# A change to a kernel

A Trainium2 kernel in Tile for eight cores. Each change is traced through the code before it is run; then its result is given, and at the end why.

## The inputs

From the reference program:

~~~python
D_MODEL = 1024
BATCH = 1
SEQ = 512
DEPTH = 2
HEAD_DIM = 64
N_EVEN = (DEPTH + 1) // 2
N_ODD = DEPTH // 2
NORM_EPS = 1e-6
D_FF = ((8 * D_MODEL // 3 + 255) // 256) * 256
POOL_WINDOWS = (2, 4, 8, 16)
POOL_GROUPS = len(POOL_WINDOWS)
POOL_WIDTH = D_MODEL // 4
POOL_GC = POOL_WIDTH // POOL_GROUPS
ATTN_Q_HEADS = (3 * D_MODEL // 4) // HEAD_DIM
ATTN_KV_HEADS = ATTN_Q_HEADS // 3
GQA_GROUP = ATTN_Q_HEADS // ATTN_KV_HEADS
WINDOW = 128
ATTN_BLOCK = 128
ROPE_THETA = 10000.0
EVEN_IN = POOL_WIDTH + (ATTN_Q_HEADS + 2 * ATTN_KV_HEADS) * HEAD_DIM
EVEN_MIX = POOL_WIDTH + ATTN_Q_HEADS * HEAD_DIM
CONV_CH = D_MODEL // 2
CONV_K = 31
SSM_INNER = D_MODEL
SSM_HEAD_DIM = 64
SSM_HEADS = SSM_INNER // SSM_HEAD_DIM
SSM_GROUPS = 4
SSM_STATE = 128
SSM_CONV = 4
SSM_CHUNK = 128
SSM_XBC = SSM_INNER + 2 * SSM_GROUPS * SSM_STATE
ODD_IN = 2 * CONV_CH + SSM_INNER + SSM_XBC + 2 * SSM_HEADS
ODD_MIX = CONV_CH + SSM_INNER
~~~

The reference program's inputs, by name, type and shape, before any split over the cores:

~~~text
x: bfloat16 [1, 512, 1024]
norm_w: bfloat16 [2, 6, 1024]
ffn_w_gate: bfloat16 [2, 2, 1024, 2816]
ffn_w_up: bfloat16 [2, 2, 1024, 2816]
ffn_w_down: bfloat16 [2, 2, 2816, 1024]
ev_w_in: bfloat16 [1, 1024, 1536]
ev_pool_w: bfloat16 [1, 4, 64, 64]
ev_pool_scale: bfloat16 [1, 256]
ev_sink: bfloat16 [1, 12]
ev_w_out: bfloat16 [1, 1024, 1024]
od_w_in: bfloat16 [1, 1024, 4128]
cv_dw_w: bfloat16 [1, 31, 512]
cv_dw_b: bfloat16 [1, 512]
cv_ln_g: bfloat16 [1, 512]
cv_ln_b: bfloat16 [1, 512]
ssm_conv_w: bfloat16 [1, 4, 2048]
ssm_conv_b: bfloat16 [1, 2048]
ssm_A_log: bfloat16 [1, 2, 16]
ssm_dt_bias: bfloat16 [1, 2, 16]
ssm_D: bfloat16 [1, 16]
ssm_norm_w: bfloat16 [1, 1024]
od_w_out: bfloat16 [1, 1536, 1024]
~~~

## The kernel

This version passes the check below. Parts that the changes do not touch are left out, as marked.

~~~python
import numpy as np
import concourse.bass as bass
from concourse import mybir
BF = mybir.dt.bfloat16
F32 = mybir.dt.float32
I32 = mybir.dt.int32
AF = mybir.ActivationFunctionType
OP = mybir.AluOpType
AX = mybir.AxisListType
GROUPS = [list(range(8))]
P = 128
D = 1024
# ... lines 13 to 15 left out
def input_shard_spec():
    every = ("core_a", "core_b", "hbm")
    pair = ("core_a", "core_b")
    return {
# ... lines 20 to 26 left out
        "cv_dw_b": (None, every),
        "ssm_A_log": (None, None, every),
        "ssm_dt_bias": (None, None, every),
        "ssm_D": (None, every),
    }
def _own_tokens(b, par):
    r = np.arange(8)[:, None]
    i = np.arange(16)[None, :]
    return (b * 256 + 32 * r + 16 * par + i).reshape(-1)
def _tables():
    t = {}
    inv = 1.0 / (10000.0 ** (np.arange(0, 64, 2, dtype=np.float32) / 64.0))
    ang = np.arange(512, dtype=np.float32)[:, None] * inv[None, :].astype(np.float32)
    cos = np.tile(np.cos(ang).T, (4, 1)).astype(np.float32)
    sin = np.tile(np.sin(ang).T, (4, 1)).astype(np.float32)
    t["kcs"] = np.stack([cos, sin], 1)
    q = np.zeros((2, P, 2, 2, P), np.float32)
    mask = np.zeros((2, P, 2, 384), np.float32)
    for par in range(2):
        for b in range(2):
            tok = _own_tokens(b, par)
            q[par, :, b, 0] = cos[:, tok] * 0.125
            q[par, :, b, 1] = sin[:, tok] * 0.125
            keys = 128 * b + np.arange(384)
            mask[par, :, b] = np.where(np.abs(tok[:, None] - keys[None]) <= 128, 0.0, NEG)
    t["qcs"] = q
    t["mask"] = mask
    rot = np.zeros((P, P), np.float32)
    for base in (0, 64):
        for i in range(32):
            rot[base + 32 + i, base + i] = -1.0
            rot[base + i, base + 32 + i] = 1.0
    t["rot"] = rot
    pm = np.zeros((4, 2, P, 2, 3, P), np.float32)
    for g, w in enumerate((2, 4, 8, 16)):
        full = np.zeros((512, 512), np.float32)
        for tt in range(512):
            lo, hi = max(tt - w // 2, 0), min(tt + w - w // 2, 512)
            full[lo:hi, tt] = 1.0 / (hi - lo)
            full[tt, tt] -= 1.0
        for par in range(2):
            for b in range(2):
                cols = full[128 * b:128 * b + 384][:, _own_tokens(b, par)]
                pm[g, par, :, b] = cols.reshape(3, P, P).transpose(1, 0, 2)
    t["pm"] = pm
    k = np.arange(P)
# ... lines 73 to 78 stand in the diff
    import contextlib
    with contextlib.ExitStack() as es:
        _body(tc, ins, outs, es)
def _body(tc, ins, outs, es):
    import contextlib
    nc = tc.nc
    V, A, G, T, SY = nc.vector, nc.scalar, nc.gpsimd, nc.tensor, nc.sync
    out = outs[0]
    import ml_dtypes
    tabs = _tables()
    def inline(name, arr, dt):
        a = arr.astype(ml_dtypes.bfloat16) if dt == BF else arr.astype(np.float32)
        return nc.inline_tensor(np.ascontiguousarray(a), name="tab_" + name)
    pid = nc.sync.partition_id()
    par = pid % 2
    grp = pid // 2
    ppar = nc.tensor.partition_id() % 2
    W = es.enter_context(tc.sbuf_pool(name="w", bufs=1))
    EV = contextlib.ExitStack()
    X = es.enter_context(tc.sbuf_pool(name="x", bufs=2))
    TMP = es.enter_context(tc.sbuf_pool(name="tmp", bufs=2))
    E_ = EV.enter_context(tc.sbuf_pool(name="even", bufs=1))
    cur = [W]
    PGU = es.enter_context(tc.psum_pool(name="pgu", bufs=3))
    PDN = es.enter_context(tc.psum_pool(name="pdn", bufs=3))
    PSM = es.enter_context(tc.psum_pool(name="psm", bufs=2))
    def wtile(shape, dt, name):
        return cur[0].tile(shape, dt, name=name, tag=name)
    def load(name, shape, dt, src, eng=SY):
        t = wtile(shape, dt, name)
        eng.dma_start(out=t[:], in_=src)
# ... lines 110 to 217 stand in the diff
            inc = cc.remote_dma_broadcast_einops(dst, src, remote_sem=recv, rearrange=pattern)
            cc.wait_inc(recv, inc, acquire=[dst])
    def allgather(dst, src, pattern, stream):
        with tc.collective(replica_groups=GROUPS, shared_outs=[dst], sems=1, stream=stream) as cc:
            (recv,) = cc.sems
            inc = cc.remote_dma_broadcast_einops(dst, src, remote_sem=recv, repeat=pattern)
            cc.wait_inc(recv, inc, acquire=[dst])
# ... lines 225 to 252 stand in the diff
        xw = TMP.tile([P, 8, 32], F32, name="xw", tag="xw")
        V.tensor_tensor(out=xw[:], in0=x[:], in1=bc_t(nwh[:, nidx, :], 32), op=OP.mult)
# ... lines 255 to 263 stand in the diff
        mw = TMP.tile([P, 8, 32], F32, name="mw", tag="mw")
        V.tensor_tensor(out=mw[:], in0=m, in1=bc_t(nwh[:, nidx, :], 32), op=OP.mult)
        r = rstd(sq)
        t = TMP.tile([P, 8, 32], F32, name="t", tag="t")
        V.tensor_tensor(out=t[:], in0=mw[:], in1=bc_j(r[:, 0:32]), op=OP.mult)
# ... lines 269 to 300 stand in the diff
        for r in range(8):
            mm(pm_[:].rearrange("p j t -> p (j t)"), ident[:], rcv[:, r, :], r == 0, r == 7)
        return pm_[:]
# ... lines 304 to 321 stand in the diff
    def rope(o, ps, n, cos, sin, width):
        raw = TMP.tile([P, 256], BF, name="raw", tag="raw")
        A.activation(raw[:n, :width], ps, AF.Copy)
        pr = PSM.tile([P, 256], F32, name="pr", tag="sm")
        mm(pr[:n, :width], rot[:n, :n], raw[:n, :width], True, True)
        t1 = TMP.tile([P, 256], F32, name="t1", tag="t1")
        V.tensor_tensor(out=t1[:n, :width], in0=ps, in1=cos, op=OP.mult)
        t2 = TMP.tile([P, 256], F32, name="t2", tag="t2")
        V.tensor_tensor(out=t2[:n, :width], in0=pr[:n, :width], in1=sin, op=OP.mult)
        V.tensor_tensor(out=o, in0=t1[:n, :width], in1=t2[:n, :width], op=OP.add)
    def even_in(b):
        xb = xn[b]
# ... lines 334 to 340 stand in the diff
        pt = PSM.tile([P, 2, 128], BF, name="vt", tag="sm")
        for i in range(2):
            T.transpose(pt[:, i, :], vu[:, i * 128:i * 128 + 128], ident[:])
        V.tensor_copy(out=VU[:, 2 * b:2 * b + 2, :], in_=pt[:])
        pq = PGU.tile([P, 2, P], F32, name="pq", tag="gu")
        for i, (lo, n) in enumerate(((0, 128), (128, 64))):
            for j in range(8):
                mm(pq[:n, i, :], wq[:, j, lo:lo + n], xb[:, :, j, bass.ds(ppar * 16, 16)], j == 0, j == 7)
        for i, n in enumerate((128, 64)):
            rope(Q[b][i][:], pq[:n, i, :], n, qcs[:n, b, 0, :], qcs[:n, b, 1, :], P)
    def even_attn(b):
        mix = X.tile([P, 2, P], BF, name="mix", tag="mix")
        pp = PSM.tile([P, P], F32, name="pp", tag="sm")
        for kb in range(3):
            mm(pp[:64, :], VU[:, b + kb, 64:128], pm[:, b, kb, :], kb == 0, kb == 2)
        pl = TMP.tile([64, P], BF, name="pl", tag="pl")
        V.tensor_copy(out=pl[:], in_=pp[:64, :])
        py = PSM.tile([P, P], F32, name="py", tag="sm")
        mm(py[:64, :], poolw[:], pl[:], True, True)
        V.tensor_scalar(out=mix[64:128, 1, :], in0=py[:64, :], scalar1=pscf[:], scalar2=None, op0=OP.mult)
        pts = [PDN.tile([P, 3, P], BF, name="pts", tag="dn") for _ in range(3)]
        for h in range(3):
            sc = PGU.tile([P, 384], F32, name="sc", tag="gu")
            lo = 64 * (h % 2)
            mm(sc[:], Q[b][h // 2][lo:lo + 64, :], KT[lo:lo + 64, b * 128:b * 128 + 384], True, False)
            mm(sc[:], ident[:], mask[:, b, :], False, True)
            mx = TMP.tile([P, 1], F32, name="mx", tag="mx")
            V.tensor_reduce(out=mx[:], in_=sc[:], axis=AX.X, op=OP.max)
            ng = TMP.tile([P, 1], F32, name="ng", tag="ng")
            V.tensor_scalar(out=ng[:], in0=mx[:], scalar1=sinkf[:, h:h + 1], scalar2=-1.0, op0=OP.max, op1=OP.mult)
            pr = TMP.tile([P, 384], BF, name="pr", tag="prb")
            dn = TMP.tile([P, 1], F32, name="dnm", tag="dnm")
            A.activation(pr[:], sc[:], AF.Exp, bias=ng[:], accum_out=dn[:])
            es_ = TMP.tile([P, 1], F32, name="es", tag="es")
            A.activation(es_[:], sinkf[:, h:h + 1], AF.Exp, bias=ng[:])
            V.tensor_tensor(out=dn[:], in0=dn[:], in1=es_[:], op=OP.add)
            rd = TMP.tile([P, 1], F32, name="rd", tag="rd")
            V.reciprocal(out=rd[:], in_=dn[:])
            pn = TMP.tile([P, 384], BF, name="pn", tag="pn")
            V.tensor_scalar(out=pn[:], in0=pr[:], scalar1=rd[:], scalar2=None, op0=OP.mult)
            for kb in range(3):
                T.transpose(pts[kb][:, h, :], pn[:, kb * 128:kb * 128 + 128], ident[:])
        po = PSM.tile([P, 3, P], F32, name="po", tag="sm")
        for kb in range(3):
            pt = TMP.tile([P, 3, P], BF, name="pt", tag="pt")
            if kb == 1:
                A.activation(pt[:], pts[kb][:], AF.Copy)
            else:
                V.tensor_copy(out=pt[:], in_=pts[kb][:])
            mm(po[:64], VU[:, b + kb, 0:64], pt[:], kb == 0, kb == 2)
        V.tensor_copy(out=mix[0:64, 0, :], in_=po[:64, 0, :])
# ... lines 392 to 398 stand in the diff
                for c in range(2):
                    mm(ps[:, jj, :], wov[:, c, 4 * jq + jj, :], mix[:, c, :], c == 0, c == 1)
            o = snd[:, :, 4 * jq:4 * jq + 4, :].rearrange("p s j t -> p j s t")
            i = ps[:].rearrange("p j (s t) -> p j s t", s=8)
            if jq:
                V.tensor_copy(out=o, in_=i)
            else:
                A.activation(o, i, AF.Copy)
        rcv = X.tile([P, 8, 8, 16], BF, name="esrcv", tag=f"esrcv{b}", bufs=1)
        alltoall(rcv[:].rearrange("p r j t -> p r (j t)"), snd[:].rearrange("p s j t -> p s (j t)"), "R p S f -> S p R f", f"s{b}")
        pm_ = PSM.tile([P, 8, 2, 16], F32, name="esum", tag="sm")
        for q in range(2):
            for g in range(4):
                mm(pm_[:, :, q, :], ident[:], rcv[:, 2 * g + q, :, :], g == 0, g == 3)
# ... lines 413 to 434 stand in the diff
    T.transpose(pt[:, 32:48], dwr[:], ident[:16, :16])
    T.transpose(pt[:, 48:80], vrow[:], ident[:32, :32])
# ... lines 437 to 459 stand in the diff
    V.memset(GT[:], 0.0)
    XP = wtile([P, 3, 516], BF, "XP")
    V.memset(XP[:], 0.0)
    ZS = wtile([P, 512], BF, "ZS")
    dtr = wtile([P, 4, 4], F32, "dtr")
    def odd_in(b):
        xb = xn[b]
        ps = PGU.tile([P, 2, 256], F32, name="oab", tag="gu")
        for i, w in enumerate((wab, wz)):
            for j in range(8):
                mm(ps[:, i, :], w[:, j, :], xb[:, :, j, :], j == 0, j == 7)
        th = TMP.tile([64, 256], BF, name="th", tag="th")
        A.activation(th[:], ps[64:128, 0, :], AF.Tanh, scale=0.5)
        c0 = 15 + 256 * b
        V.scalar_tensor_tensor(out=GT[0:64, c0:c0 + 256], in0=th[:], scalar=1.0, in1=ps[0:64, 0, :], op0=OP.add, op1=OP.mult)
        V.scalar_tensor_tensor(out=GT[64:128, c0 - 1:c0 + 255], in0=th[:], scalar=1.0, in1=ps[0:64, 0, :], op0=OP.add, op1=OP.mult)
        A.activation(ZS[:, b * 256:b * 256 + 256], ps[:, 1, :], AF.Silu)
        for s in range(3):
            p2 = PGU.tile([P, 256], F32, name="oxb", tag="gu")
            for j in range(8):
                mm(p2[:], wxbc[:, j, s, :], xb[:, :, j, :], j == 0, j == 7)
            V.tensor_copy(out=XP[:, s, 2 + b * 256:258 + b * 256], in_=p2[:])
        pd = PSM.tile([P, 2, 4], F32, name="pd", tag="sm")
        pdt = PSM.tile([4, 256], F32, name="pdt", tag="sm")
        for j in range(8):
            mm(pdt[:], wdt[:, j, :], xb[:, :, j, :], j == 0, j == 7)
        dtT = TMP.tile([4, 256], F32, name="dtT", tag="dtT")
        V.tensor_copy(out=dtT[:], in_=pdt[:])
        for i in range(2):
            mm(pd[:, i, :], dtT[:, i * 128:i * 128 + 128], identf[:], True, True)
        V.tensor_tensor(out=dtr[:, 2 * b:2 * b + 2, :], in0=pd[:], in1=dtbf[:].unsqueeze(1).to_broadcast([P, 2, 4]), op=OP.add)
    for b in range(2):
        odd_in(b)
    pc = PDN.tile([P, 512], F32, name="pc", tag="dn")
    for i in range(16):
        mm(pc[:64, :], DW[:, i, :], GT[:, 2 * i:2 * i + 512], i == 0, i == 15)
    cvs = wtile([64, 8, 2, 32], BF, "cvs")
    A.activation(cvs[:].rearrange("p s b t -> p b s t"), pc[:64, :].rearrange("p (b s t) -> p b s t", b=2, s=8), AF.Identity, bias=vec[0:64, 72:73])
    cvr = wtile([64, 8, 64], BF, "cvr")
    alltoall(cvr[:], cvs[:].rearrange("p s b t -> p s (b t)"), "R p S f -> S p R f", "s0")
    XBC = [wtile([P, 512], BF, f"xbc{s}") for s in range(3)]
    for s in range(3):
        ps = PGU.tile([P, 512], F32, name="c4", tag="gu")
        for k in range(4):
            mm(ps[:], CW[:, 4 * s + k, :], XP[:, s, k:k + 512], k == 0, k == 3)
        A.activation(XBC[s][:], ps[:], AF.Silu, bias=vec[:, 12 + s:13 + s])
# ... lines 506 to 511 stand in the diff
    A.activation(ex[:], ab[:], AF.Exp, scale=-1.0)
    ln = t16("ln")
    A.activation(ln[:], ex[:], AF.Ln, bias=1.0)
    dt = t16("dt")
    V.scalar_tensor_tensor(out=dt[:], in0=dtr[:], scalar=0.0, in1=ln[:], op0=OP.max, op1=OP.add)
    av = t16("av")
    V.tensor_tensor(out=av[:], in0=dt[:], in1=aneg[:].rearrange("p d h -> p (d h)").unsqueeze(1).to_broadcast([P, 4, 4]), op=OP.mult)
    ahi = t16("ahi", BF)
    V.tensor_copy(out=ahi[:], in_=av[:])
    alo = t16("alo", BF)
    V.tensor_tensor(out=alo[:], in0=av[:], in1=ahi[:], op=OP.subtract)
    nhi = t16("nhi", BF)
    V.tensor_scalar(out=nhi[:], in0=ahi[:], scalar1=-1.0, scalar2=None, op0=OP.mult)
    nlo = t16("nlo", BF)
    V.tensor_scalar(out=nlo[:], in0=alo[:], scalar1=-1.0, scalar2=None, op0=OP.mult)
    pa = PSM.tile([P, 2, 4, 4], F32, name="pa", tag="sm")
    mm(pa[:, 0].rearrange("p c k -> p (c k)"), onesf[:], av[:].rearrange("p c k -> p (c k)"), True, True)
    for d in range(2):
        mm(pa[:, 1, :, 2 * d:2 * d + 2], tri[:, d, :], av[:, :, 2 * d:2 * d + 2], True, True)
    tot = t16("tot")
    V.tensor_copy(out=tot[:], in_=pa[:, 0])
    dec = t16("dec")
    V.tensor_tensor(out=dec[:], in0=tot[:], in1=pa[:, 1], op=OP.subtract)
    A.activation(dec[:], dec[:], AF.Exp)
    V.tensor_tensor(out=dec[:], in0=dec[:], in1=dt[:], op=OP.mult)
    cdk = t16("cdk")
    A.activation(cdk[:], tot[:], AF.Exp)
    ptx = PDN.tile([P, 4, P], BF, name="ptx", tag="dn")
    ptb = PDN.tile([P, 4, P], BF, name="ptb", tag="dn")
    for c in range(4):
        T.transpose(ptx[:, c, :], xT[:, c * 128:c * 128 + 128], ident[:])
        T.transpose(ptb[:, c, :], BT[:, c * 128:c * 128 + 128], ident[:])
    Btok = wtile([P, 4, P], BF, "Btok")
    A.activation(Btok[:], ptb[:], AF.Copy)
# ... lines 546 to 548 left out
    for d in range(2):
        V.tensor_tensor(out=Xdt[:, d], in0=xv4, in1=dt[:, :, 2 * d:2 * d + 2].unsqueeze(3).to_broadcast([P, 4, 2, 64]), op=OP.mult)
        V.tensor_tensor(out=Xst[:, :, d], in0=xv4, in1=dec[:, :, 2 * d:2 * d + 2].unsqueeze(3).to_broadcast([P, 4, 2, 64]), op=OP.mult)
    pcb = PDN.tile([P, 4, P], F32, name="pcb", tag="dn")
    for c in range(4):
        mm(pcb[:, c, :], BT[:, c * 128:c * 128 + 128], CT[:, c * 128:c * 128 + 128], True, True)
    CBT = wtile([P, 4, P], BF, "CBT")
    A.activation(CBT[:], pcb[:], AF.Copy)
    pst = [PDN.tile([P, 2, 2, P], F32, name="pst", tag="dn") for _ in range(2)]
# ... lines 558 to 561 left out
    for d in range(2):
# ... lines 563 to 571 left out
        lo = 1 if d == 0 else 0
        V.tensor_copy(out=prevb[:, d, lo:lo + 3, :], in_=prev[:, d, lo:lo + 3, :])
    ML, CS = {}, {}
    for d in range(2):
        for h in range(2):
# ... lines 577 to 587 left out
            for c in range(4):
                mm(pl2[:, c, :], ahi[:, c, col:col + 1].to_broadcast([P, P]), trib[:, d, :], True, False)
                mm(pl2[:, c, :], alo[:, c, col:col + 1].to_broadcast([P, P]), trib[:, d, :], False, False)
                mm(pl2[:, c, :], trib[:, d, :], nhi[:, c, col:col + 1].to_broadcast([P, P]), False, False)
                mm(pl2[:, c, :], trib[:, d, :], nlo[:, c, col:col + 1].to_broadcast([P, P]), False, False)
                mm(pl2[:, c, :], ident[:], trineg[:, d, :], False, True)
            le = TMP.tile([P, 512], BF, name="le", tag="le")
            A.activation(le[:], pl2[:].rearrange("p c l -> p (c l)"), AF.Exp)
            ml = wtile([P, 4, P], BF, f"ml{d}{h}")
            V.tensor_tensor(out=ml[:].rearrange("p c l -> p (c l)"), in0=le[:], in1=CBT[:].rearrange("p c l -> p (c l)"), op=OP.mult)
            ML[d, h] = ml
    py = PSM.tile([P, 512], F32, name="py2", tag="sm")
    for c in range(4):
        cs_ = slice(c * 128, c * 128 + 128)
        mm(py[:, cs_], DS[:], xT[:, cs_], True, False)
        for h in range(2):
            o = py[64 * h:64 * h + 64, cs_]
            for d in range(2):
                if (d == 0 and c > 0) or (d == 1 and c < 3):
                    mm(o, prevb[:, d, c, 64 * h:64 * h + 64], CS[d, h][:, cs_], False, False)
                mm(o, Xdt[:, d, c, h, :], ML[d, h][:, c, :], False, d == 1)
    ysn = wtile([P, 8, 2, 32], BF, "ysn")
    V.tensor_tensor(out=ysn[:].rearrange("p s b t -> p b s t"), in0=py[:].rearrange("p (b s t) -> p b s t", b=2, s=8), in1=ZS[:].rearrange("p (b s t) -> p b s t", b=2, s=8), op=OP.mult)
    yrc = wtile([P, 8, 64], BF, "yrc")
    alltoall(yrc[:], ysn[:].rearrange("p s b t -> p s (b t)"), "R p S f -> S p R f", "s1")
    pmu = PSM.tile([P, 64], F32, name="pmu", tag="sm")
    for r in range(8):
        mm(pmu[:64, :], onesc[:], cvr[:, r, :], r == 0, r == 7)
    xc = wtile([64, 8, 64], F32, "xc")
    V.tensor_tensor(out=xc[:], in0=cvr[:], in1=bc_j(pmu[:64, :]), op=OP.subtract)
    sqc = wtile([64, 8, 64], BF, "sqc")
    A.activation(sqc[:], xc[:], AF.Square)
    rc = rstd(sqc, 8, onesc, 64, 64)
    V.tensor_tensor(out=xc[:], in0=xc[:], in1=bc_j(rc[:64, 0:64]), op=OP.mult)
    V.tensor_tensor(out=xc[:], in0=xc[:], in1=vec[0:64, 56:64].unsqueeze(2).to_broadcast([64, 8, 64]), op=OP.mult)
    V.tensor_tensor(out=xc[:], in0=xc[:], in1=vec[0:64, 64:72].unsqueeze(2).to_broadcast([64, 8, 64]), op=OP.add)
    GP = wtile([P, 4, 64], BF, "GP")
    xcv = xc[:].rearrange("p (r two) t -> p two r t", two=2)
    for two in range(2):
        A.activation(GP[64 * two:64 * two + 64], xcv[:, two], AF.Silu)
    sqy = wtile([P, 8, 64], BF, "sqy")
    A.activation(sqy[:], yrc[:], AF.Square)
    yw = wtile([P, 8, 64], F32, "yw")
    V.tensor_tensor(out=yw[:], in0=yrc[:], in1=bc_t(vec[:, 48:56], 64), op=OP.mult)
    ry = rstd(sqy, 8, None, P, 64)
# ... lines 633 to 648 stand in the diff
        xb = TMP.tile([P, 8, 32], BF, name="xb", tag="xb")
        V.tensor_copy(out=xb[:], in_=x[b][:])
        pt = PSM.tile([32, 8, P], BF, name="ot", tag="sm")
# ... lines 652 to 658 stand in the diff
            og = W.tile([P, 12, D], BF, name="og0", tag="odo")[0:32, 0:8, :]
        allgather(og, ot[:], "R p d -> S p R d", f"s{b}")
        SY.dma_start(out=out[0, b * 256:b * 256 + 256, :].rearrange("(r t) d -> t r d", t=32), in_=og)
~~~

## The check

Each version is built for the chip and then run in the instruction-level simulator with its race detector on. The run must end, and the outputs must be finite and agree with the reference within bounds. A version can fail by a data race, a semaphore race, a deadlock, NaN or inf, wrong values, a read of memory that it has not written, or a refusal by the build. The simulator fills memory that was never written with NaN and refuses most reads of bytes that still belong to an earlier tile. Tile gives a tile its slot at its first write; tiles of one tag take their slots in the order in which the code first writes them, while other ready work may be reordered; a deadlock over slots is found when the kernel is built.

## Change 1, to the kernel above

~~~diff
--- before.py
+++ after.py
@@ -73,6 +73,7 @@
     tri = np.stack([(k[:, None] <= k[None]), (k[:, None] >= k[None])], 1).astype(np.float32)
     t["tri"] = tri
     t["trineg"] = np.where(tri > 0, 0.0, NEG).astype(np.float32)
+    t["ident2"] = np.tile(np.eye(64, dtype=np.float32), (2, 1))
     t["ident"] = np.eye(P, dtype=np.float32)
     return t
 def kernel(tc, ins, outs):
@@ -110,108 +111,136 @@
         return t
     def mm(o, l, r, start, stop, **k):
         return T.matmul(o, lhsT=l, rhs=r, start=start, stop=stop, **k)
+    pending = []
+    def dma(o, i):
+        pending.append((o, i))
+    SYNC = mybir.DependencyInfo(mybir.DependencyClass.Sync, mybir.DependencyReason.DATA)
+    def release(n, after=None):
+        for _ in range(min(n, len(pending))):
+            o, i = pending.pop(0)
+            d = SY.dma_start(out=o, in_=i)
+            if after is not None:
+                tc.add_manual_dep(d.ins, after.ins.name, SYNC, reason="load pacing")
+    def load(name, shape, dt, src):
+        t = wtile(shape, dt, name)
+        dma(t[:], src)
+        return t
     xtok = []
     for b in range(2):
         t = wtile([32, D], BF, f"xtok{b}")
-        SY.dma_start(out=t[:], in_=ins["x"][0, bass.ds(pid * 32 + 256 * b, 32), :])
+        dma(t[:], ins["x"][0, bass.ds(pid * 32 + 256 * b, 32), :])
         xtok.append(t)
     ident = load("ident", [P, P], BF, inline("ident", tabs["ident"], BF)[:])
-    nw = load("nw", [P, 12, 8], BF, ins["norm_w"].rearrange("l n (p j) -> p (l n) j", p=P))
+    nwr = load("nwr", [96, P], BF, ins["norm_w"].rearrange("l n (j p) -> (l n j) p", p=P))
     ffw = {}
     def load_ffn(l, i):
         t = W.tile([P, 8704], BF, name=f"fw{l}{i}", tag=f"fw{i}")
-        wg = t[:, 0:2816].rearrange("p (j f) -> p j f", j=8)
-        wu = t[:, 2816:5632].rearrange("p (j f) -> p j f", j=8)
+        for k, n in enumerate(("ffn_w_gate", "ffn_w_up")):
+            w = ins[n][l, i].rearrange("(j p) f -> p j f", p=P)
+            for hh in range(2):
+                o = k * 2816 + hh * 1408
+                dma(t[:, o:o + 1408].rearrange("p (j f) -> p j f", j=4), w[:, 4 * hh:4 * hh + 4])
         wd = t[:, 5632:8704].rearrange("p (c d) -> p c d", c=3)
-        SY.dma_start(out=wg, in_=ins["ffn_w_gate"][l, i].rearrange("(p j) f -> p j f", p=P))
-        SY.dma_start(out=wu, in_=ins["ffn_w_up"][l, i].rearrange("(p j) f -> p j f", p=P))
-        SY.dma_start(out=wd[:, 0:2, :], in_=ins["ffn_w_down"][l, i, 0:256, :].rearrange("(c p) d -> p c d", p=P))
-        SY.dma_start(out=wd[0:96, 2, :], in_=ins["ffn_w_down"][l, i, 256:352, :])
-        ffw[(l, i)] = (wg, wu, wd)
+        dma(wd[:, 0, :], ins["ffn_w_down"][l, i, 0:128, :])
+        dma(wd[:, 1, :], ins["ffn_w_down"][l, i, 128:256, :])
+        dma(wd[0:96, 2, :], ins["ffn_w_down"][l, i, 256:352, :])
+        ffw[(l, i)] = t
     load_ffn(0, 0)
+    release(100)
     ones = wtile([P, P], BF, "ones")
     V.memset(ones[:], 1.0 / 1024.0)
     onesc = wtile([64, 64], BF, "onesc")
     V.memset(onesc[:], 1.0 / 512.0)
     onesf = wtile([P, P], F32, "onesf")
     V.memset(onesf[:], 1.0)
+    pnw = PSM.tile([P, 96], BF, name="pnw", tag="sm")
+    T.transpose(pnw[:], nwr[:], ident[:96, :96])
     nwh = wtile([P, 12, 8], F32, "nwh")
-    for l in range(2):
-        for n in range(6):
-            V.tensor_scalar(out=nwh[:, l * 6 + n, :], in0=nw[:, l * 6 + n, :], scalar1=0.5 if n in (1, 5) else 1.0, scalar2=None, op0=OP.mult)
+    V.tensor_copy(out=nwh[:].rearrange("p n j -> p (n j)"), in_=pnw[:])
+    for n in (1, 5, 7, 11):
+        V.tensor_scalar(out=nwh[:, n, :], in0=nwh[:, n, :], scalar1=0.5, scalar2=None, op0=OP.mult)
+    ww = wtile([P, 5, 8], F32, "ww")
+    nwp = nwh[:].rearrange("p (k two) j -> p k two j", two=2)
+    V.tensor_tensor(out=ww[:], in0=nwp[:, 0:5, 1, :], in1=nwp[:, 1:6, 0, :], op=OP.mult)
     cur[0] = E_
-    evw = ins["ev_w_in"][0].rearrange("(p j) c -> p j c", p=P)
-    wq = load("wq", [P, 8, 192], BF, evw[:, :, bass.ds(grp * 192 + 256, 192)])
+    evw = ins["ev_w_in"][0].rearrange("(j p) c -> p j c", p=P)
     wkk = wtile([P, 8, 128], BF, "wkk")
     wvu = wtile([P, 8, 128], BF, "wvu")
     for h in range(2):
-        SY.dma_start(out=wkk[:, :, h * 64:h * 64 + 64], in_=evw[:, :, bass.ds(grp * 64 + 1024, 64)])
-    SY.dma_start(out=wvu[:, :, 0:64], in_=evw[:, :, bass.ds(grp * 64 + 1280, 64)])
-    SY.dma_start(out=wvu[:, :, 64:128], in_=evw[:, :, bass.ds(grp * 64, 64)])
+        dma(wkk[:, :, h * 64:h * 64 + 64], evw[:, :, bass.ds(grp * 64 + 1024, 64)])
+    dma(wvu[:, :, 0:64], evw[:, :, bass.ds(grp * 64 + 1280, 64)])
+    dma(wvu[:, :, 64:128], evw[:, :, bass.ds(grp * 64, 64)])
+    wq = wtile([P, 8, 192], BF, "wq")
+    dma(wq[:, 0:4], evw[:, 0:4, bass.ds(grp * 192 + 256, 192)])
+    dma(wq[:, 4:8], evw[:, 4:8, bass.ds(grp * 192 + 256, 192)])
     rot = load("rot", [P, P], BF, inline("rot", tabs["rot"], BF)[:])
-    kcs = load("kcs", [P, 2, 512], F32, inline("kcs", tabs["kcs"], F32)[:])
+    kcs = load("kcs", [P, 2, 512], BF, inline("kcs", tabs["kcs"], BF)[:])
     qcs = wtile([P, 2, 2, P], F32, "qcs")
-    SY.dma_start(out=qcs[:], in_=inline("qcs", tabs["qcs"].reshape(2, P, -1), F32)[bass.ds(par, 1)].rearrange("o p (b c t) -> (o p) b c t", b=2, c=2))
+    dma(qcs[:], inline("qcs", tabs["qcs"].reshape(2, P, -1), F32)[bass.ds(par, 1)].rearrange("o p (b c t) -> (o p) b c t", b=2, c=2))
+    pm = wtile([P, 2, 3, P], BF, "pm")
+    dma(pm[:], inline("pm", tabs["pm"].reshape(8, P, -1), BF)[bass.ds(pid, 1)].rearrange("o p (b c t) -> (o p) b c t", b=2, c=3))
     mask = wtile([P, 2, 384], BF, "mask")
-    SY.dma_start(out=mask[:], in_=inline("mask", tabs["mask"].reshape(2, P, -1), BF)[bass.ds(par, 1)].rearrange("o p (b k) -> (o p) b k", b=2))
-    pm = wtile([P, 2, 3, P], BF, "pm")
-    SY.dma_start(out=pm[:], in_=inline("pm", tabs["pm"].reshape(8, P, -1), BF)[bass.ds(pid, 1)].rearrange("o p (b c t) -> (o p) b c t", b=2, c=3))
-    sinkb = load("sinkb", [P, 3], BF, ins["ev_sink"][0:1, :].partition_broadcast(P) if False else ins["ev_sink"][0:1, :].broadcast_to([P, 3]))
+    dma(mask[:], inline("mask", tabs["mask"].reshape(2, P, -1), BF)[bass.ds(par, 1)].rearrange("o p (b k) -> (o p) b k", b=2))
+    sinkb = load("sinkb", [P, 3], BF, ins["ev_sink"][0:1, :].broadcast_to([P, 3]))
     poolw = load("poolw", [64, 64], BF, ins["ev_pool_w"][0, 0])
     pscale = load("pscale", [64, 1], BF, ins["ev_pool_scale"].rearrange("o c -> c o"))
     wo = wtile([P, 2, D], BF, "wo")
-    SY.dma_start(out=wo[:, 0, :], in_=ins["ev_w_out"][0, bass.ds(grp * 192 + 256, 128), :])
-    SY.dma_start(out=wo[0:64, 1, :], in_=ins["ev_w_out"][0, bass.ds(grp * 192 + 384, 64), :])
-    SY.dma_start(out=wo[64:128, 1, :], in_=ins["ev_w_out"][0, bass.ds(grp * 64, 64), :])
-    pscf = wtile([64, 1], F32, "pscf")
-    V.tensor_copy(out=pscf[:], in_=pscale[:])
-    sinkf = wtile([P, 3], F32, "sinkf")
-    V.tensor_copy(out=sinkf[:], in_=sinkb[:])
+    dma(wo[:, 0, :], ins["ev_w_out"][0, bass.ds(grp * 192 + 256, 128), :])
+    dma(wo[0:64, 1, :], ins["ev_w_out"][0, bass.ds(grp * 192 + 384, 64), :])
+    dma(wo[64:128, 1, :], ins["ev_w_out"][0, bass.ds(grp * 64, 64), :])
+    n_even = len(pending)
     load_ffn(0, 1)
     cur[0] = W
-    odw = ins["od_w_in"][0].rearrange("(p j) c -> p j c", p=P)
-    wab = wtile([P, 8, 128], BF, "wab")
-    SY.dma_start(out=wab[:, :, 0:64], in_=odw[:, :, bass.ds(pid * 64, 64)])
-    SY.dma_start(out=wab[:, :, 64:128], in_=odw[:, :, bass.ds(pid * 64 + 512, 64)])
-    wz = load("wz", [P, 8, 128], BF, odw[:, :, bass.ds(pid * 128 + 1024, 128)])
-    wxbc = wtile([P, 8, 3, 128], BF, "wxbc")
-    SY.dma_start(out=wxbc[:, :, 0, :], in_=odw[:, :, bass.ds(pid * 128 + 2048, 128)])
-    SY.dma_start(out=wxbc[:, :, 1, :], in_=odw[:, :, bass.ds(grp * 128 + 3072, 128)])
-    SY.dma_start(out=wxbc[:, :, 2, :], in_=odw[:, :, bass.ds(grp * 128 + 3584, 128)])
-    wdt = wtile([P, 8, 4], BF, "wdt")
-    SY.dma_start(out=wdt[:, :, 0:2], in_=odw[:, :, bass.ds(pid * 2 + 4096, 2)])
-    SY.dma_start(out=wdt[:, :, 2:4], in_=odw[:, :, bass.ds(pid * 2 + 4112, 2)])
-    tri = load("tri", [P, 2, P], F32, inline("tri", tabs["tri"], F32)[:])
-    trib = load("trib", [P, 2, P], BF, inline("trib", tabs["tri"], BF)[:])
-    identf = load("identf", [4, 4], F32, inline("identf", tabs["ident"][:4, :4], F32)[:])
-    trineg = load("trineg", [P, 2, P], BF, inline("trineg", tabs["trineg"], BF)[:])
+    odw = ins["od_w_in"][0].rearrange("(j p) c -> p j c", p=P)
     rows = wtile([32, P], BF, "rows")
     V.memset(rows[:], 0.0)
     cw = ins["ssm_conv_w"][0]
     cb = ins["ssm_conv_b"]
     for s, off in enumerate((pid * 128, grp * 128 + 1024, grp * 128 + 1536)):
-        SY.dma_start(out=rows[4 * s:4 * s + 4, :], in_=cw[:, bass.ds(off, 128)])
-        SY.dma_start(out=rows[12 + s:13 + s, :], in_=cb[:, bass.ds(off, 128)])
+        dma(rows[4 * s:4 * s + 4, :], cw[:, bass.ds(off, 128)])
+        dma(rows[12 + s:13 + s, :], cb[:, bass.ds(off, 128)])
     dwr = wtile([16, P], BF, "dwr")
     V.memset(dwr[:], 0.0)
     dwsrc = ins["cv_dw_w"][0]
-    SY.dma_start(out=dwr[0:15, :], in_=dwsrc[0:30, :].rearrange("(i t) c -> i (t c)", t=2))
-    SY.dma_start(out=dwr[15:16, 0:64], in_=dwsrc[30:31, :])
+    dma(dwr[0:15, :], dwsrc[0:30, :].rearrange("(i t) c -> i (t c)", t=2))
+    dma(dwr[15:16, 0:64], dwsrc[30:31, :])
     vrow = wtile([32, P], BF, "vrow")
     V.memset(vrow[:], 0.0)
-    SY.dma_start(out=vrow[0:8, :], in_=ins["ssm_norm_w"].rearrange("o (r p) -> (o r) p", p=P))
-    SY.dma_start(out=vrow[8:16, 0:64], in_=ins["cv_ln_g"].rearrange("o (r p) -> (o r) p", p=64))
-    SY.dma_start(out=vrow[16:24, 0:64], in_=ins["cv_ln_b"].rearrange("o (r p) -> (o r) p", p=64))
-    SY.dma_start(out=vrow[24:25, 0:64], in_=ins["cv_dw_b"][:, :])
+    dma(vrow[0:8, :], ins["ssm_norm_w"].rearrange("o (r p) -> (o r) p", p=P))
+    dma(vrow[8:16, 0:64], ins["cv_ln_g"].rearrange("o (r p) -> (o r) p", p=64))
+    dma(vrow[16:24, 0:64], ins["cv_ln_b"].rearrange("o (r p) -> (o r) p", p=64))
+    dma(vrow[24:25, 0:64], ins["cv_dw_b"][:, :])
     alog = load("alog", [P, 2, 2], BF, ins["ssm_A_log"][0:1].broadcast_to([P, 2, 2]))
     dtb = load("dtb", [P, 2, 2], BF, ins["ssm_dt_bias"][0:1].broadcast_to([P, 2, 2]))
     dsk = wtile([P, 1], BF, "dsk")
     for h in range(2):
-        SY.dma_start(out=dsk[64 * h:64 * h + 64, :], in_=ins["ssm_D"][0:1, h:h + 1].broadcast_to([64, 1]))
+        dma(dsk[64 * h:64 * h + 64, :], ins["ssm_D"][0:1, h:h + 1].broadcast_to([64, 1]))
+    tri = load("tri", [P, 2, P], F32, inline("tri", tabs["tri"], F32)[:])
+    trib = load("trib", [P, 2, P], BF, inline("trib", tabs["tri"], BF)[:])
+    identf = load("identf", [4, 4], F32, inline("identf", tabs["ident"][:4, :4], F32)[:])
+    trineg = load("trineg", [P, 2, P], BF, inline("trineg", tabs["trineg"], BF)[:])
+    ident2 = load("ident2", [P, 64], BF, inline("ident2", tabs["ident2"], BF)[:])
+    n_small = len(pending)
+    wab = wtile([P, 8, 128], BF, "wab")
+    dma(wab[:, :, 0:64], odw[:, :, bass.ds(pid * 64, 64)])
+    dma(wab[:, :, 64:128], odw[:, :, bass.ds(pid * 64 + 512, 64)])
+    wz = wtile([P, 8, 128], BF, "wz")
+    wxbc = wtile([P, 8, 3, 128], BF, "wxbc")
+    for hh in range(2):
+        js = slice(4 * hh, 4 * hh + 4)
+        dma(wz[:, js], odw[:, js, bass.ds(pid * 128 + 1024, 128)])
+        dma(wxbc[:, js, 0, :], odw[:, js, bass.ds(pid * 128 + 2048, 128)])
+        dma(wxbc[:, js, 1, :], odw[:, js, bass.ds(grp * 128 + 3072, 128)])
+        dma(wxbc[:, js, 2, :], odw[:, js, bass.ds(grp * 128 + 3584, 128)])
+    wdt = wtile([P, 8, 4], BF, "wdt")
+    dma(wdt[:, :, 0:2], odw[:, :, bass.ds(pid * 2 + 4096, 2)])
+    dma(wdt[:, :, 2:4], odw[:, :, bass.ds(pid * 2 + 4112, 2)])
     odo = wtile([P, 12, D], BF, "odo")
     odo_y, odo_g = odo[:, 0:8], odo[:, 8:12]
-    SY.dma_start(out=odo_y, in_=ins["od_w_out"][0, 512:1536, :].rearrange("(r p) d -> p r d", p=P))
-    SY.dma_start(out=odo_g, in_=ins["od_w_out"][0, 0:512, :].rearrange("(r p) d -> p r d", p=P))
+    def load_odo():
+        for r in range(12):
+            lo = 512 + r * 128 if r < 8 else (r - 8) * 128
+            dma(odo[:, r, :], ins["od_w_out"][0, lo:lo + 128, :])
     def alltoall(dst, src, pattern, stream):
         with tc.collective(replica_groups=GROUPS, shared_outs=[dst], sems=1, stream=stream) as cc:
             (recv,) = cc.sems
@@ -225,28 +254,30 @@
     def rstd(sq, n=8, ones_t=None, np_=P, width=32):
         ps = PSM.tile([P, 64], F32, name="st", tag="sm")
         o = ones if ones_t is None else ones_t
+        w_ = (slice(0, np_), slice(0, width))
         for j in range(n):
-            mm(ps[:np_, :width], o[:np_, :np_], sq[:np_, j, :], j == 0, j == n - 1)
+            mm(ps[w_], o[:np_, :np_], sq[:np_, j, :], j == 0, j == n - 1)
         r = TMP.tile([P, 64], F32, name="r", tag="r")
-        w_ = (slice(0, np_), slice(0, width))
         ms = TMP.tile([P, 64], F32, name="ms", tag="ms")
         V.tensor_scalar(out=ms[w_], in0=ps[w_], scalar1=EPS, scalar2=None, op0=OP.add)
-        sh = TMP.tile([P, 64], I32, name="sh", tag="sh")
-        V.tensor_scalar(out=sh[w_], in0=ms[w_].bitcast(I32), scalar1=1, scalar2=None, op0=OP.arith_shift_right)
         y = TMP.tile([P, 64], F32, name="y", tag="y")
-        V.tensor_scalar(out=y[w_].bitcast(I32), in0=sh[w_], scalar1=-1.0, scalar2=float(0x5F3759DF), op0=OP.mult, op1=OP.add)
+        V.tensor_scalar(out=y[w_].bitcast(I32), in0=ms[w_].bitcast(I32), scalar1=-0.5, scalar2=float(0x5F3759DF), op0=OP.mult, op1=OP.add)
         for it in range(2):
             a = TMP.tile([P, 64], F32, name="na", tag="na")
             V.scalar_tensor_tensor(out=a[w_], in0=y[w_], scalar=-0.5, in1=y[w_], op0=OP.mult, op1=OP.mult)
             V.tensor_tensor(out=a[w_], in0=a[w_], in1=ms[w_], op=OP.mult)
-            o = r if it else TMP.tile([P, 64], F32, name="y1", tag="y1")
-            V.scalar_tensor_tensor(out=o[w_], in0=a[w_], scalar=1.5, in1=y[w_], op0=OP.add, op1=OP.mult)
-            y = o
+            o_ = r if it else TMP.tile([P, 64], F32, name="y1", tag="y1")
+            V.scalar_tensor_tensor(out=o_[w_], in0=a[w_], scalar=1.5, in1=y[w_], op0=OP.add, op1=OP.mult)
+            y = o_
         return r
     def bc_t(w, t):
         return w.unsqueeze(2).to_broadcast([P, 8, t])
     def bc_j(r, n=8):
         return r.unsqueeze(1).to_broadcast([r.shape[0], n, r.shape[1]])
+    def gather(snd, b):
+        xn = X.tile([P, 8, 8, 32], BF, name="xn", tag=f"xn{b}", bufs=1)
+        allgather(xn[:], snd, "R p j t -> S p R j t", f"s{b}")
+        return xn
     def prenorm_send(x, nidx, b):
         sq = TMP.tile([P, 8, 32], BF, name="sq", tag="sq")
         A.activation(sq[:], x[:], AF.Square)
@@ -255,9 +286,16 @@
         r = rstd(sq)
         snd = TMP.tile([P, 8, 32], BF, name="agsnd", tag=f"agsnd{b}", bufs=2)
         V.tensor_tensor(out=snd[:], in0=xw[:], in1=bc_j(r[:, 0:32]), op=OP.mult)
-        xn = X.tile([P, 8, 8, 32], BF, name="xn", tag=f"xn{b}", bufs=1)
-        allgather(xn[:], snd[:], "R p j t -> S p R j t", f"s{b}")
-        return xn
+        return gather(snd[:], b)
+    def send_scale(x, b):
+        sq = TMP.tile([P, 8, 32], BF, name="sq", tag="sq")
+        A.activation(sq[:], x[:], AF.Square)
+        r = rstd(sq)
+        rs = TMP.tile([P, 32], F32, name="rs", tag=f"rs{b}")
+        V.tensor_copy(out=rs[:], in_=r[:, 0:32])
+        ra = X.tile([P, 8, 32], F32, name="ra", tag=f"ra{b}")
+        allgather(ra[:], rs[:], "R p t -> S p R t", f"r{b}")
+        return ra
     def postnorm(m, x, nidx, b):
         sq = TMP.tile([P, 8, 32], BF, name="sq", tag="sq")
         A.activation(sq[:], m, AF.Square)
@@ -269,32 +307,61 @@
         xo = X.tile([P, 8, 32], F32, name="xs", tag=f"xs{b}")
         V.tensor_tensor(out=xo[:], in0=t[:], in1=x[:], op=OP.add)
         return xo
-    def ffn(b, key, xn):
-        wg, wu, wd = ffw[key]
+    def into_ffn(m, x, nidx, b):
+        sq = TMP.tile([P, 8, 32], BF, name="sq", tag="sq")
+        A.activation(sq[:], m, AF.Square)
+        mww = TMP.tile([P, 8, 32], F32, name="mww", tag="mww")
+        V.tensor_tensor(out=mww[:], in0=m, in1=bc_t(ww[:, nidx // 2, :], 32), op=OP.mult)
+        xw = TMP.tile([P, 8, 32], F32, name="xw", tag="xw")
+        V.tensor_tensor(out=xw[:], in0=x[:], in1=bc_t(nwh[:, nidx + 1, :], 32), op=OP.mult)
+        mw = TMP.tile([P, 8, 32], F32, name="mw", tag="mw")
+        V.tensor_tensor(out=mw[:], in0=m, in1=bc_t(nwh[:, nidx, :], 32), op=OP.mult)
+        r = rstd(sq)
+        t = TMP.tile([P, 8, 32], F32, name="t", tag="t")
+        V.tensor_tensor(out=t[:], in0=mww[:], in1=bc_j(r[:, 0:32]), op=OP.mult)
+        snd = TMP.tile([P, 8, 32], BF, name="agsnd", tag=f"agsnd{b}", bufs=2)
+        V.tensor_tensor(out=snd[:], in0=t[:], in1=xw[:], op=OP.add)
+        xn = gather(snd[:], b)
+        t2 = TMP.tile([P, 8, 32], F32, name="t2", tag="t2x")
+        V.tensor_tensor(out=t2[:], in0=mw[:], in1=bc_j(r[:, 0:32]), op=OP.mult)
+        xo = X.tile([P, 8, 32], F32, name="xs", tag=f"xs{b}")
+        V.tensor_tensor(out=xo[:], in0=t2[:], in1=x[:], op=OP.add)
+        return xo, (xn, send_scale(xo, b))
+    def ffn(b, key, xr, loads=(0, 0, 0, 0, 0, 0, 0)):
+        xn, ra = xr
+        fw = ffw[key]
+        rb = ra[:].rearrange("p r t -> p (r t)")
         h = X.tile([P, 3, 256], BF, name="h", tag="h")
         for f in range(3):
             M = MS[f]
             ps = PGU.tile([P, 2, 256], F32, name="gu", tag="gu")
-            for g, w in enumerate((wg, wu)):
+            for g in range(2):
                 for j in range(8):
-                    mm(ps[:M, g, :], w[:, j, f * 128:f * 128 + M], xn[:, :, j, :], j == 0, j == 7)
+                    o = g * 2816 + j * 352 + f * 128
+                    k = mm(ps[:, g, :], fw[:, o:o + 128], xn[:, :, j, :], j == 0, j == 7)
+            gr = TMP.tile([P, 256], F32, name="gr", tag="gr")
+            V.tensor_tensor(out=gr[:M], in0=ps[:M, 0, :], in1=rb[:M], op=OP.mult)
             sg = TMP.tile([P, 256], BF, name="sg", tag="sg")
-            A.activation(sg[:M], ps[:M, 0, :], AF.Silu)
-            V.tensor_tensor(out=h[:M, f, :], in0=sg[:M], in1=ps[:M, 1, :], op=OP.mult)
+            A.activation(sg[:M], gr[:M], AF.Silu)
+            ur = TMP.tile([P, 256], BF, name="ur", tag="ur")
+            V.tensor_tensor(out=ur[:M], in0=ps[:M, 1, :], in1=rb[:M], op=OP.mult)
+            V.tensor_tensor(out=h[:M, f, :], in0=sg[:M], in1=ur[:M], op=OP.mult)
+            release(loads[f], k)
         snd = X.tile([P, 8, 8, 32], BF, name="rssnd", tag=f"rssnd{b}", bufs=1)
-        wdv = wd.rearrange("p c (q j) -> p c j q", j=8)
+        wdv = fw[:, 5632:8704].rearrange("p (c j q) -> p c j q", c=3, j=8)
         for jp in range(4):
             ps = PDN.tile([P, 2, 256], F32, name="dn", tag="dn")
             for jj in range(2):
                 for f in range(3):
                     M = MS[f]
-                    mm(ps[:, jj, :], wdv[:M, f, 2 * jp + jj, :], h[:M, f, :], f == 0, f == 2)
+                    k = mm(ps[:, jj, :], wdv[:M, f, 2 * jp + jj, :], h[:M, f, :], f == 0, f == 2)
             o = snd[:, :, 2 * jp:2 * jp + 2, :].rearrange("p s j t -> p j s t")
             i = ps[:].rearrange("p j (s t) -> p j s t", s=8)
-            if jp % 2:
+            if jp == 3:
                 V.tensor_copy(out=o, in_=i)
             else:
                 A.activation(o, i, AF.Copy)
+            release(loads[3 + jp], k)
         rcv = X.tile([P, 8, 256], BF, name="rsrcv", tag=f"rsrcv{b}", bufs=1)
         alltoall(rcv[:], snd[:].rearrange("p s j t -> p s (j t)"), "R p S f -> S p R f", f"s{b}")
         pm_ = PSM.tile([P, 8, 32], F32, name="sum", tag="sm")
@@ -304,18 +371,26 @@
     x = []
     for b in range(2):
         pt = PSM.tile([P, 8, 32], BF, name="xt", tag="sm")
-        xv = xtok[b][:].rearrange("t (p j) -> t j p", j=8)
+        xv = xtok[b][:].rearrange("t (j p) -> t j p", j=8)
         for j in range(8):
             T.transpose(pt[:, j, :], xv[:, j, :], ident[:32, :32])
         xs = X.tile([P, 8, 32], F32, name="xs", tag=f"xs{b}")
         V.tensor_copy(out=xs[:], in_=pt[:])
         x.append(xs)
-    xn = [prenorm_send(x[b], 0, b) for b in range(2)]
-    for b in range(2):
-        m = ffn(b, (0, 0), xn[b])
+    xn = [None, None]
+    for b in range(2):
+        snd = TMP.tile([P, 8, 32], BF, name="agsnd", tag=f"agsnd{b}", bufs=2)
+        V.tensor_tensor(out=snd[:], in0=x[b][:], in1=bc_t(nwh[:, 0, :], 32), op=OP.mult)
+        xn[b] = (gather(snd[:], b), send_scale(x[b], b))
+    for b in range(2):
+        m = ffn(b, (0, 0), xn[b], (2, 2, 2, 1, 1, 1, 0) if b == 0 else (2, 2, 2, 1, 1, 1, 0))
         x[b] = postnorm(m, x[b], 1, b)
         xn[b] = prenorm_send(x[b], 2, b)
     cur[0] = E_
+    pscf = wtile([64, 1], F32, "pscf")
+    V.tensor_copy(out=pscf[:], in_=pscale[:])
+    sinkf = wtile([P, 3], F32, "sinkf")
+    V.tensor_copy(out=sinkf[:], in_=sinkb[:])
     KT = wtile([P, 512], BF, "KT")
     VU = wtile([P, 4, 128], BF, "VU")
     Q = [[wtile([P, P], BF, f"q{b}0"), wtile([64, P], BF, f"q{b}1")] for b in range(2)]
@@ -334,7 +409,8 @@
         ps = PGU.tile([P, 2, 256], F32, name="kv", tag="gu")
         for i, w in enumerate((wkk, wvu)):
             for j in range(8):
-                mm(ps[:, i, :], w[:, j, :], xb[:, :, j, :], j == 0, j == 7)
+                k = mm(ps[:, i, :], w[:, j, :], xb[:, :, j, :], j == 0, j == 7)
+            release(2, k)
         rope(KT[:, b * 256:b * 256 + 256], ps[:, 0, :], P, kcs[:, 0, b * 256:b * 256 + 256], kcs[:, 1, b * 256:b * 256 + 256], 256)
         vu = TMP.tile([P, 256], BF, name="vu", tag="vu")
         A.activation(vu[:], ps[:, 1, :], AF.Copy)
@@ -392,7 +468,7 @@
         A.activation(mix[64:128, 0, :], po[:64, 1, :], AF.Copy)
         V.tensor_copy(out=mix[0:64, 1, :], in_=po[:64, 2, :])
         snd = X.tile([P, 8, 8, 16], BF, name="essnd", tag=f"essnd{b}", bufs=1)
-        wov = wo[:].rearrange("p c (q j) -> p c j q", j=8)
+        wov = wo[:].rearrange("p c (j q) -> p c j q", j=8)
         for jq in range(2):
             ps = PDN.tile([P, 4, P], F32, name="eo", tag="dn")
             for jj in range(4):
@@ -413,22 +489,14 @@
         return pm_[:].rearrange("p j q t -> p j (q t)")
     for b in range(2):
         even_in(b)
+    load_ffn(1, 0)
+    load_odo()
     for b in range(2):
         m = even_attn(b)
-        x[b] = postnorm(m, x[b], 3, b)
-        xn[b] = prenorm_send(x[b], 4, b)
-    for b in range(2):
-        if b == 0:
-            load_ffn(1, 0)
-        m = ffn(b, (0, 1), xn[b])
-        x[b] = postnorm(m, x[b], 5, b)
-        xn[b] = prenorm_send(x[b], 6, b)
-    for b in range(2):
-        if b == 0:
-            load_ffn(1, 1)
-        m = ffn(b, (1, 0), xn[b])
-        x[b] = postnorm(m, x[b], 7, b)
-        xn[b] = prenorm_send(x[b], 8, b)
+        x[b], xn[b] = into_ffn(m, x[b], 3, b)
+    for b in range(2):
+        m = ffn(b, (0, 1), xn[b], (3, 3, 3, 1, 1, 1, 1))
+        x[b], xn[b] = into_ffn(m, x[b], 5, b)
     cur[0] = W
     pt = PSM.tile([P, 128], BF, name="vt1", tag="sm")
     T.transpose(pt[:, 0:32], rows[:], ident[:32, :32])
@@ -437,23 +505,23 @@
     vec = wtile([P, 80], F32, "vec")
     V.tensor_copy(out=vec[:], in_=pt[:, 0:80])
     CW = wtile([P, 12, P], BF, "CW")
-    for i in range(12):
-        G.tensor_scalar(out=CW[:, i, :], in0=ident[:], scalar1=vec[:, i:i + 1], scalar2=None, op0=OP.mult)
+    V.tensor_tensor(out=CW[:], in0=ident[:].unsqueeze(1).to_broadcast([P, 12, P]), in1=vec[:, 0:12].unsqueeze(2).to_broadcast([P, 12, P]), op=OP.mult)
     DW = wtile([P, 16, 64], BF, "DW")
     dwh = wtile([P, 16], F32, "dwh")
     V.tensor_scalar(out=dwh[:], in0=vec[:, 32:48], scalar1=0.5, scalar2=None, op0=OP.mult)
-    for i in range(16):
-        G.tensor_scalar(out=DW[0:64, i, :], in0=ident[0:64, 0:64], scalar1=dwh[0:64, i:i + 1], scalar2=None, op0=OP.mult)
-        G.tensor_scalar(out=DW[64:128, i, :], in0=ident[64:128, 64:128], scalar1=dwh[64:128, i:i + 1], scalar2=None, op0=OP.mult)
+    V.tensor_tensor(out=DW[:], in0=ident2[:].unsqueeze(1).to_broadcast([P, 16, 64]), in1=dwh[:].unsqueeze(2).to_broadcast([P, 16, 64]), op=OP.mult)
     dskf = wtile([P, 1], F32, "dskf")
     V.tensor_copy(out=dskf[:], in_=dsk[:])
     DS = wtile([P, P], BF, "DS")
-    G.tensor_scalar(out=DS[:], in0=ident[:], scalar1=dskf[:], scalar2=None, op0=OP.mult)
-    aneg = wtile([P, 2, 2], F32, "aneg")
-    A.activation(aneg[:], alog[:], AF.Exp)
-    V.tensor_scalar(out=aneg[:], in0=aneg[:], scalar1=-1.0, scalar2=None, op0=OP.mult)
+    V.tensor_scalar(out=DS[:], in0=ident[:], scalar1=dskf[:], scalar2=None, op0=OP.mult)
     dtbf = wtile([P, 4], F32, "dtbf")
     V.tensor_copy(out=dtbf[:], in_=dtb[:].rearrange("p a b -> p (a b)"))
+    load_ffn(1, 1)
+    for b in range(2):
+        m = ffn(b, (1, 0), xn[b], (2, 2, 2, 2, 1, 1, 1))
+        x[b] = postnorm(m, x[b], 7, b)
+        xn[b] = prenorm_send(x[b], 8, b)
+    release(100)
     EV.close()
     cur[0] = es.enter_context(tc.sbuf_pool(name="odd", bufs=1, reuse_waits="tile"))
     GT = wtile([P, 544], BF, "GT")
@@ -506,6 +574,10 @@
     xT, BT, CT = XBC
     def t16(name, dt=F32):
         return wtile([P, 4, 4], dt, name)
+    A.preload_act_table_set("natural_log_exp_and_others")
+    aneg = wtile([P, 2, 2], F32, "aneg")
+    A.activation(aneg[:], alog[:], AF.Exp)
+    V.tensor_scalar(out=aneg[:], in0=aneg[:], scalar1=-1.0, scalar2=None, op0=OP.mult)
     ab = t16("ab")
     V.scalar_tensor_tensor(out=ab[:], in0=dtr[:], scalar=-1.0, in1=dtr[:], op0=OP.mult, op1=OP.max)
     ex = t16("ex")
@@ -633,16 +705,15 @@
     YN = wtile([P, 8, 64], BF, "YN")
     V.tensor_tensor(out=YN[:], in0=yw[:], in1=bc_j(ry[:, 0:64]), op=OP.mult)
     po = PDN.tile([P, 8, 64], F32, name="po2", tag="dn")
-    ogv = odo_g.rearrange("p r (q j) -> p r j q", j=8)
-    oyv = odo_y.rearrange("p r (q j) -> p r j q", j=8)
+    ogv = odo_g.rearrange("p r (j q) -> p r j q", j=8)
+    oyv = odo_y.rearrange("p r (j q) -> p r j q", j=8)
     for j in range(8):
         for r in range(4):
             mm(po[:, j, :], ogv[:, r, j, :], GP[:, r, :], r == 0, False)
         for r in range(8):
             mm(po[:, j, :], oyv[:, r, j, :], YN[:, r, :], False, r == 7)
     for b in range(2):
-        x[b] = postnorm(po[:, :, 32 * b:32 * b + 32], x[b], 9, b)
-        xn[b] = prenorm_send(x[b], 10, b)
+        x[b], xn[b] = into_ffn(po[:, :, 32 * b:32 * b + 32], x[b], 9, b)
     for b in range(2):
         m = ffn(b, (1, 1), xn[b])
         x[b] = postnorm(m, x[b], 11, b)
@@ -652,7 +723,7 @@
         for j in range(8):
             T.transpose(pt[:, j, :], xb[:, j, :], ident[:])
         ot = W.tile([32, D], BF, name="ot", tag=f"xtok{b}")
-        V.tensor_copy(out=ot[:].rearrange("t (p j) -> t j p", j=8), in_=pt[:])
+        V.tensor_copy(out=ot[:].rearrange("t (j p) -> t j p", j=8), in_=pt[:])
         if b:
             og = W.tile([P, 8704], BF, name="og1", tag="fw0")[0:32, 0:8192].rearrange("p (r d) -> p r d", r=8)
         else:
~~~

### Trace

1. The diff, hunk by hunk.
 - `_tables`: adds `ident2`, [128, 64].
 - Loads: `dma` appends to `pending`, and `release(n, after)` issues the first n entries, each with a manual dependency on a matmul. Weights move to the `(j p)` layout. `ffw` holds the whole `fw` tile, and `nwr` is transposed through PSM into `nwh`. `ww` is new.
 - `rstd`: the shift becomes a multiply by -0.5. `gather` and `send_scale` are new; the latter uses streams `r0`/`r1` and tags `rs{b}`, `ra{b}`.
 - `into_ffn` is new. `ffn` takes `(xn, ra)`, always writes 128 rows of `ps`, and calls `release`.
 - Start: xtok view, first norm folded, release counts for `(0, 0)`; `pscf`/`sinkf` move later.
 - `even_in`: `release(2, k)`. `wov` gets a new view.
 - Main sequence: `load_ffn(1, 0)`, `load_odo()`, `load_ffn(1, 1)` move. CW, DW and DS are built on VectorE. `release(100)` stands after `ffn(1, 0)`.
 - Tail: `aneg` moves, and the output views change.

2. `ident2` stacks eye(64) twice, so row 64+i has its one at column i. `DW[:, i, :]` multiplies it by `dwh[:, i]` per partition. Both halves match the two removed `G.tensor_scalar` lines, the second of which took `ident[64:128, 64:128]`. CW and DW have SBUF operands on VectorE with equal shapes [128, 12, 128] and [128, 16, 64]. These close.

3. Does the widened gate matmul read columns that nobody wrote? `o = g * 2816 + j * 352 + f * 128`, width 128. For f=2, j=0, g=0 the columns are 256..384, of which 352..384 belong to j=1. For g=0, j=7 they are 2720..2848, reaching 32 columns into the up weights. For g=1, j=7 they are 5536..5664, reaching 32 columns into `wd[:, 0, :]`, which is loaded on all 128 partitions. Consumers use `ps[:M]`, M being `MS[f]`, so the surplus rows are not used. Given a loaded tile, the read is covered. `wd` chunk 2 is loaded on 96 partitions; `MS` itself is left out, but 352 - 256 = 96.

4. Is the algebra of `into_ffn` right? The new residual is x + m·r·w; the sent value is (m·r·w[n] + x)·w[n+1], through `ww[:, nidx // 2]`. For nidx=3 that is index 1, the product of norms 3 and 4. For 5 it is index 2, norms 5 and 6; for 9 it is index 4, norms 9 and 10. The missing per-token rstd travels in `ra`, and `rb` multiplies gate and up after the linear matmul. The fold is consistent. PSUM inputs pair with an SBUF `rb`, so there is one PSUM tensor per VectorE instruction.

5. The `rstd` seed: -0.5·bits + 0x5F3759DF computed in fp32 rounds by tens of integer units near 2^30. That is a tiny relative seed error, which two Newton steps absorb.

6. Now the queue: for every weight, is its DMA issued before its first reader is written? The first `release(100)` empties 2 xtok + ident + nwr + 7 from `load_ffn(0, 0)`, 11 entries. After that entries are numbered from 1:
 - wkk 1-2, wvu 3-4, wq 5-6, rot 7, kcs 8, qcs 9, pm 10, mask 11, sinkb 12, poolw 13, pscale 14, wo 15-17.
 - `load_ffn(0, 1)`: four gate/up halves and three down chunks, 18-24.
 - rows 25-30, dwr 31-32, vrow 33-36, alog 37, dtb 38, dsk 39-40, tri 41, trib 42, identf 43, trineg 44, ident2 45.
 - wab 46-47, the `hh` loop 2 × 4 = 48-55, wdt 56-57.

7. Releases through the even block. `ffn(0, 0)` uses (2, 2, 2, 1, 1, 1, 0) = 9 per b; two calls make 18. So 1-17 are out before `pscf` reads pscale and before `even_in` reads wkk, wvu and wq. In `even_in`, `release(2, k)` sits in the `for i` body: 2 × 2 × 2 = 8, total 26. `ffn(0, 1)` needs 18-24, and they are out. This part closes.

8. Then `load_ffn(1, 0)` appends behind 57, as 58-64, and `load_odo()` as 65-76. `ffn(0, 1)` uses (3, 3, 3, 1, 1, 1, 1) = 13 per b, 26 for both, total 52. The vector preparation reads rows, dwr, vrow, dtb, dsk and ident2, at most 45, so those are out. `load_ffn(1, 1)` appends 77-83.

9. `ffn(1, 0)`, b=0, f=0, g=0, j=0: `mm(ps[:, 0, :], fw[:, 0:128], ...)` with `fw = ffw[(1, 0)]`, the tile of entries 58-64. Has any of these been issued? The total is 52, so entries 53-57 (odd weights) still stand ahead. Every release call up to here is in the printed lines, and none lies between the last `ffn(0, 1)` and this matmul. So no write to this tile precedes the read.

10. Does the release inside the call close it? `release(loads[f], k)` comes after the matmuls of f: after f=0 the total is 54, after f=1 it is 56, after f=2 it is 58. Entry 58, the first half of the gate weights, is issued only after all 48 gate/up matmuls of b=0, and waits for `k`. The down loop adds 2, 1, 1, 1, giving 60, 61, 62, 63. `wd[:, 0, :]` is entry 62, yet it is read in the first down group, at total 58. So all three chunks are read unwritten too. For b=1 entry 64 goes out after f=0, too late for b=0.

11. How does it show? The tile has tag `fw0` and one slot, and receives that slot at its first write, which is after these reads in code order. The matmuls read a tile nothing has written; Tile's dependencies follow code order, so the later DMA is ordered after them as a write after read. The exposure is a read of memory without its own data: NaN-filled bytes or the bytes of `fw(0, 0)`. A slot deadlock or build refusal is a neighbouring form, since the DMA also waits on `k`.

12. Remaining places: `release(100)` after `ffn(1, 0)` drains wz, wxbc, wdt, odo and `fw(1, 1)` before `odd_in` and the last `ffn`. Those readers are covered. `alog` (37) is out before `aneg`.

13. Forecast: the one certain fault, on every schedule, is the arithmetic of `pending`: 52 entries released against 58-64 needed for `ffw[(1, 0)]`. It should be met as a read of a tile not yet written, ahead of any comparison of values; a deadlock at the build is second.

Verdict before the run: it reads memory that it has not written, or goes out of bounds (chance of passing: 4 in 100).

### Result

The version read memory that it had not written, or went out of bounds.

~~~text
concourse.bass_interp.WorkerFailure: Worker process crashed during simulation: 1 (exit code 1), 2 (exit code 1), 4 (exit code 1), 5 (exit code 1), 6 (exit code 1), 7 (exit code 1), 8 (exit code 1)
Worker 1 raised RuntimeError: Attempt to read data for sbuf tensor fw10_827 (id: 161) accessed memory that's potentially conflicting with
- fw00_123 (line 137, id: 10)
(The other workers' errors are in this exception's `raised`, and on stderr.)
~~~

## Trying a fix

Steps 8 to 10 found it: `ffn(1, 0)` starts with 52 entries released while `ffw[(1, 0)]` is 58 to 64. Worker 1's unwritten `fw10_827` (id 161) therefore meets the bytes of `fw00_123` (id 10) in tag `fw0`. Twelve more entries are due first; the paced counts of `ffn(0, 1)` can supply them.

~~~diff
--- before.py
+++ after.py
@@ -496,5 +496,5 @@
         x[b], xn[b] = into_ffn(m, x[b], 3, b)
     for b in range(2):
-        m = ffn(b, (0, 1), xn[b], (3, 3, 3, 1, 1, 1, 1))
+        m = ffn(b, (0, 1), xn[b], (5, 5, 5, 1, 1, 1, 1))
         x[b], xn[b] = into_ffn(m, x[b], 5, b)
     cur[0] = W
~~~

Each call of `ffn(0, 1)` now releases 19, so 26 + 38 = 64, exactly the last chunk of `fw10`. The old tile's readers in `ffn(0, 0)` all come earlier. The two calls of `ffn(1, 0)` ask for 22 and find 19 left, which covers `odo` and `fw11`. No tile or space is added. The risk is a second fault in the altered collectives or folded norms that the crash hid; the printed algebra closes. Chance of passing: 84 in 100.

The patched version passed the check.

The run confirms that the raised counts cure the fault on the check; the patched version was not run on a chip. 26 + 38 = 64 puts all of `fw10` out before `ffn(1, 0)`. Every load after the first eleven is now paced, but entries 30 and 31 and every entry from 33 on leave earlier; twelve more are out by the end of `ffn(0, 1)`, the last of them after its final down group. That leaves the `release(100)` after `ffn(1, 0)` nothing to issue. A `release(12)` before the `ffn(1, 0)` loop is another place; no run tested the altered norms alone.

## Why change 1 failed

An entry of `pending` must be issued before its reader is written: Tile's order follows the code, so it cannot put a later load ahead of an earlier read. The rule comes from code and message. Before the change, `load_ffn` issued its own `SY.dma_start` ahead of the matmuls. A chip would be harmed (not run): by the code the gate and up matmuls of b=0 would multiply by the older tile's weights.

The trace in hindsight. The forecast was right. Step 9 decided it and step 10 showed that the releases inside the call come too late. Both recount correctly, and the patched version, which changes only the counts, passed.

Step 12 is false where it says "`release(100)` after `ffn(1, 0)` drains wz, wxbc, wdt, odo and `fw(1, 1)`". By then 52 + 22 = 74 entries are out. Entries 48-57 (wz, wxbc, wdt) have gone, and the call issues only 75-83: the last two odo rows and the seven `fw(1, 1)` entries. Its conclusion that those readers are covered stands.

Step 11 left open NaN bytes, `fw(0, 0)` bytes, a slot deadlock or a build refusal. The message settles it as the bytes of `fw(0, 0)`, met in simulation.

To carry over. When direct loads become a paced first-in first-out queue, number the entries and sum the releases up to each tile's first reader; an entry numbered beyond that sum has not been issued when it is read.
